# A change to a kernel

A Trainium2 kernel in Tile. Each change is traced through the code before it is run; then its result is given, and at the end why.

## The inputs

From the reference program:

~~~python
D_MODEL = 1024
BATCH = 1
SEQ = 1024
DEPTH = 2
N_MIXERS = 3
CHUNK = 128
NORM_EPS = 1e-6
OUT_SCALE = 0.5
SSD_EXPAND = 2
SSD_DI = SSD_EXPAND * D_MODEL
SSD_HEADDIM = 64
SSD_HEADS = SSD_DI // SSD_HEADDIM
SSD_GROUPS = 8
SSD_STATE = 128
SSD_CONV = 4
SSD_CONV_DIM = SSD_DI + 2 * SSD_GROUPS * SSD_STATE
SSD_IN = SSD_DI + SSD_CONV_DIM + SSD_HEADS
DT_MIN = 0.001
DT_MAX = 0.1
RET_HEADS = 4
RET_DK = D_MODEL // RET_HEADS
RET_DV = 2 * RET_DK
RET_DVTOT = RET_HEADS * RET_DV
RET_THETA = 10000.0
RET_IN = 2 * RET_HEADS * RET_DK + 2 * RET_DVTOT
DSA_HEADS = 16
DSA_HEADDIM = 64
DSA_KV_HEADS = 4
DSA_GQA = DSA_HEADS // DSA_KV_HEADS
DSA_WIDTH = DSA_HEADS * DSA_HEADDIM
IDX_HEADS = 16
IDX_DIM = 64
TOPK_MAX = 256
Q_BLOCK = 128
ROPE_THETA = 500000.0
ROPE_FRACTION = 4
DSA_SPLITS = (DSA_WIDTH, DSA_KV_HEADS * DSA_HEADDIM, DSA_KV_HEADS * DSA_HEADDIM,
              DSA_WIDTH, IDX_HEADS * IDX_DIM, IDX_DIM, IDX_HEADS)
DSA_IN = sum(DSA_SPLITS)
def setup_inputs(seed: int = 0) -> dict:
    key = jax.random.key(seed)
    kx, k0, k1, k2, k3, kf = jax.random.split(key, 6)
    inputs = {
        "x": jax.random.normal(kx, (BATCH, SEQ, D_MODEL), jnp.float32),
        "positions": jnp.broadcast_to(jnp.arange(SEQ, dtype=jnp.int32), (BATCH, SEQ)),
    }
    inputs.update(_ssd_params(k0, "l0_"))
    inputs.update(_ret_params(k1, "l1_"))
    inputs.update(_dsa_params(k2, "l2_"))
    inputs.update(_ssd_params(k3, "l3_"))
    inputs["final_norm"] = _gain(kf, D_MODEL)
    return inputs
def setup_inputs(seed=0):
    import zlib
    import numpy as np
    out = dict(_drawn_inputs(seed))
    spreads = {}
    factors = {'l0_norm': 3.88,
     'l0_conv_b': 3.863,
     'l0_d_skip': 8.0,
     'l0_gnorm': 5.79,
     'l1_norm': 5.175,
     'l1_gnorm': 8.0,
     'final_norm': 2.702}
    for name, (base, spread) in spreads.items():
        noise = np.random.default_rng([zlib.crc32(name.encode()), seed]).standard_normal(out[name].shape)
        drawn = base * np.exp(spread * noise) if base else spread * noise
        out[name] = __import__('jax').numpy.asarray(drawn.astype(out[name].dtype))
    for name, factor in factors.items():
        out[name] = (out[name] * factor).astype(out[name].dtype)
    return out
~~~

## The kernel

This version passes the check below. Parts that the changes do not touch are left out, as marked.

~~~python
import math
from contextlib import ExitStack
from fractions import Fraction
import numpy as np
import concourse.bacc as bacc
import concourse.bass as bass
import concourse.tile as tile
from concourse import mybir
from concourse.bass_utils import run_bass_kernel_spmd
F32 = mybir.dt.float32
F32R = mybir.dt.float32r
I32 = mybir.dt.int32
AF = mybir.ActivationFunctionType
ALU = mybir.AluOpType
PSUM = bass.MemoryType.PSUM
DRAM = bass.MemoryType.DRAM
P = 128
T = 1024
D = 1024
KT = D // P
NC = T // P
HALF = 512
EPS = 1e-6
SSD_G = 8
SSD_H = 32
SSD_HD = 64
RH = 4
DV = 512
MAGIC = 12582912.0
RSQRT_SEED = float(0x5F3759DF)
VO = dict(n0=0, gn0=8, n1=24, gn1=32, fn=48, dsk=56, cw=72, dtb=232, alog=264)
NV = 296
CO = dict(ident=0, tri=128, rowq=256, rowk=288, inv=320)
NCONST = 321
SCRATCH = 1024
LINE = 2048
XS = 1152
PAD = 1952
RPAD = 2016
# ... lines 40 to 44 left out
    for _ in range(count):
# ... lines 46 to 51 left out
        part = (rest // q) * q
# ... lines 53 to 57 left out
def merge(*seqs):
    gens = [[iter(q[0]), q[1], 0, q[2] if len(q) > 2 else 0.5] for q in seqs]
    while gens:
        gens.sort(key=lambda e: (e[2] + e[3]) / e[1])
        e = gens[0]
        try:
            next(e[0])
            e[2] += 1
        except StopIteration:
            gens.pop(0)
def take(gen, n):
    for _ in range(n):
        if next(gen, StopIteration) is StopIteration:
            return
        yield
def urgent(tc, gen):
    while True:
        with tc.high_priority():
            if next(gen, StopIteration) is StopIteration:
                return
        yield
def chain(*gens):
    for g in gens:
        yield from g
def drain(gen):
    for _ in gen:
        pass
def split(nc, hi, lo, src):
    nc.scalar.copy(hi, src)
    nc.vector.tensor_tensor(lo, src, hi.bitcast(F32), ALU.subtract)
class WStream:
    def __init__(self, nc, cx, srcs, ahead, name, pools=None):
        self.nc, self.cx, self.srcs, self.ahead, self.name = nc, cx, srcs, ahead, name
        self.pools = pools or [(cx.gp, 2)]
        self.ring = [pl for pl, n in self.pools for _ in range(n)]
        self.ready, self.next = [], 0
    def prep(self):
# ... lines 95 to 98 left out
        raw = self.cx.gp.tile([P, 1024], F32, tag="raw", bufs=self.cx.rawb, name=f"{self.name}r{i}")
# ... lines 100 to 102 left out
        hi = pool.tile([P, 1024], F32R, tag="whi", bufs=n, name=f"{self.name}h{i}")
        lo = pool.tile([P, 1024], F32R, tag="wlo", bufs=n, name=f"{self.name}l{i}")
        split(nc, hi, lo, raw)
        self.ready.append((hi, lo))
        self.next += 1
    def get(self):
        while len(self.ready) < 1 + self.ahead and self.next < len(self.srcs):
            self.prep()
        return self.ready.pop(0)
def mm3(nc, ps, ahi, alo, bhi, blo, first, last):
    nc.tensor.matmul(ps, ahi, bhi, start=first, stop=False)
    nc.tensor.matmul(ps, ahi, blo, start=False, stop=False)
    nc.tensor.matmul(ps, alo, bhi, start=False, stop=last)
class Layer0:
    def __init__(self, tc, cx):
        self.tc, self.cx, nc = tc, cx, tc.nc
        self.nc = nc
        con = cx.con
        self.es = ExitStack()
        self.ps = self.es.enter_context(tc.tile_pool(name="ps0", bufs=1, space=PSUM))
        self.sb = self.es.enter_context(tc.tile_pool(name="sb0", bufs=1, side="right"))
        self.ident = con[:, CO["ident"] : CO["ident"] + P]
        self.ones, self.ones_r = cx.ones, cx.ones_r
        self.tri = con[:, CO["tri"] : CO["tri"] + P]
        idx = {}
        for g in range(SSD_G):
            for j in range(2):
                idx[("z", g, j)] = 2 * g + j
                idx[("x", g, j)] = 16 + 2 * g + j
            idx[("B", g)] = 32 + g
            idx[("C", g)] = 40 + g
        self.steps = [[("B", 0), ("C", 0), ("x", 0, 0), ("x", 0, 1)]]
        for g in range(SSD_G):
            nxt = [("B", g + 1), ("C", g + 1), ("x", g + 1, 0), ("x", g + 1, 1)] if g + 1 < SSD_G else []
            self.steps.append(nxt + [("z", g, 0), ("z", g, 1)])
        seq = [s for st in self.steps for s in st]
        self.ws = WStream(nc, cx, [cx.w0[idx[s]] for s in seq], 1, "w0")
        self.S = [dict() for _ in range(SSD_G)]
        self.rstd = self.tile([P, T], "rstd", 1, "rstd0")
        self.dt_ps, self.first_banks = {}, []
    def tile(self, shape, tag, bufs, name):
        return self.sb.tile(shape, F32, tag=tag, bufs=bufs, name=name)
    def xtile(self, name):
        return self.cx.xs.tile([P, XS], F32, tag="xs", bufs=8, name=name)
    def load_x(self):
        nc, cx = self.nc, self.cx
        self.xr = [self.tile([P, T], "yT", 4, f"xr{k}") for k in range(4)]
        for i in range(2):
            t = self.tile([P, 2, T], "acb", 2, f"xr{4 + 2 * i}")
            self.xr += [t[:, 0, :], t[:, 1, :]]
        self.hh = [cx.act.tile([P, T], F32R, tag="act", bufs=16, name=f"hh{k}") for k in range(KT)]
        self.hl = [cx.act.tile([P, T], F32R, tag="act", bufs=16, name=f"hl{k}") for k in range(KT)]
    def split_x(self, h):
        nc, cx = self.nc, self.cx
        sl = slice(h * HALF, (h + 1) * HALF)
        if h == 0:
            self.wdt = self.tile([P, KT * SSD_H], "xdt", 2, "wdt")
# ... lines 160 to 179 left out
    def squares(self, h):
        nc, cx = self.nc, self.cx
        sl = slice(h * HALF, (h + 1) * HALF)
        for k in range(KT):
            nc.scalar.activation(self.xr[k][:, sl], self.xr[k][:, sl], AF.Square)
        n = KT
        while n > 1:
            n //= 2
            for k in range(n):
                eng = nc.vector if h and k % 2 == 0 else nc.gpsimd
                eng.tensor_tensor(self.xr[k][:, sl], self.xr[k][:, sl], self.xr[k + n][:, sl], ALU.add)
    def stats(self, h):
        nc, cx = self.nc, self.cx
        sl = slice(h * HALF, (h + 1) * HALF)
        pst = self.ps.tile([P, HALF], F32, tag="pst", bufs=1, name=f"st{h}")
        nc.tensor.matmul(pst, self.ones, self.xr[0][:, sl], start=True, stop=True)
        nc.scalar.activation(self.rstd[:, sl], pst, AF.Ln, scale=1.0 / D, bias=cx.eps)
        nc.scalar.activation(self.rstd[:, sl], self.rstd[:, sl], AF.Exp, scale=-0.5)
    def project(self, w, h, name):
        pt = self.first_banks.pop(0) if self.first_banks else self.cx.mm_tile(name)
        sl = slice(h * HALF, (h + 1) * HALF)
        for k in range(KT):
            ks = slice(k * P, (k + 1) * P)
            mm3(self.nc, pt, w[0][:, ks], w[1][:, ks], self.hh[k][:, sl], self.hl[k][:, sl], k == 0, k == KT - 1)
        return pt
    def dt_project(self, h):
        nc = self.nc
        sl = slice(h * HALF, (h + 1) * HALF)
        pt = self.dt_ps[h] = self.ps.tile([P, HALF], F32, tag="py", bufs=2, name=f"dt{h}")
        for k in range(KT):
            q = k % 4
            nc.tensor.matmul(
                pt[32 * q : 32 * q + 32], self.wdt[:, k * SSD_H : (k + 1) * SSD_H], self.xr[k][:, sl],
                start=k < 4, stop=k >= 4,
            )
    def decay(self):
        nc, cx, vec, ident = self.nc, self.cx, self.cx.vec, self.ident
        W = NC * SSD_H
        dtP = self.tile([P, T], "eab", 2, "dtP")
# ... lines 219 to 221 left out
        pre = self.tile([P, NC, SSD_H], "tof", 2, "dtpre")
# ... lines 223 to 235 left out
        pt = pre.rearrange("p c h -> p (c h)")
        small = lambda nm: self.tile([P, W], nm, 1, nm)
        temp = lambda tag, nm: self.tile([P, W], tag, 2, nm)
# ... lines 239 to 242 left out
        nc.scalar.activation(e, e, AF.Exp, scale=-1.0)
# ... lines 244 to 271 left out
        acT = self.tile([P, 2 * P], "tof", 2, "acT")
# ... lines 273 to 275 left out
        acd = cx.dram.tile([NC * SSD_H, P], F32, name="acd")
# ... lines 277 to 281 left out
        self.mask4 = self.tile([P, P], "mask4", 1, "mask4")
        nc.vector.tensor_scalar(self.mask4, self.tri, 0.25, None, ALU.mult)
        yield
    def conv_unit(self, s):
        nc, cx = self.nc, self.cx
# ... lines 287 to 298 left out
        acc = self.tile([P, T], "acc", 2, f"acc{ci}")
# ... lines 300 to 303 left out
        nc.scalar.activation(o, acc, AF.Tanh, scale=0.5)
# ... lines 305 to 307 left out
    def z_unit(self, s):
        nc = self.nc
        g, j = s[1:]
        ws = self.ws.get()
        w = self.tile([P, T], "w", 2, f"w{g}_{j}")
        for h in range(2):
            pt = self.project(ws, h, f"z{g}_{j}_{h}")
            sl = slice(h * HALF, (h + 1) * HALF)
            th = self.tile([P, HALF], "th", 1, f"tz{g}{j}{h}")
# ... lines 317 to 321 left out
    def units(self, lst):
        for s in lst:
            if s[0] == "z":
                yield from self.z_unit(s)
            else:
                yield from self.conv_unit(s)
    def load_decay(self, g, q):
        nc, st = self.nc, self.S[g]
        tensor, off = self.acd
        acb = st["acb", q] = self.tile([P, 4, 4, P], "acb", 2, f"acb{g}_{q}")
        nc.sync.dma_start(
            acb.rearrange("p c h l -> p c (h l)"),
            bass.AP(
                tensor=tensor, offset=off + (q * 4 * SSD_H + g * 4) * P,
                ap=[[0, P], [SSD_H * P, 4], [1, 4 * P]],
            ),
        )
    def front_pe(self, g, v):
        nc, st, ident = self.nc, self.S[g], self.ident
        BT, CT, X = st[("B",)], st[("C",)], [st[("x", 0)], st[("x", 1)]]
        pa = self.ps.tile([P, 2, 512], F32, tag="pa", bufs=1, name=f"pa{g}_{v}")
        for i in range(2):
            cs = slice((2 * v + i) * P, (2 * v + i + 1) * P)
            for j in range(2):
                nc.tensor.transpose(pa[:, i, j * P : (j + 1) * P], X[j][:, cs], ident)
            nc.tensor.transpose(pa[:, i, 2 * P : 3 * P], BT[:, cs], ident)
            nc.tensor.matmul(pa[:, i, 3 * P :], BT[:, cs], CT[:, cs], start=True, stop=True)
        return pa
    def front(self, g, v, pa):
# ... lines 351 to 358 left out
        bn = self.tile([P, 2, P], "bn", 2, f"bn{g}_{v}")
        cp = nc.scalar.copy(bn[:, :n, :], pa[:, :n, 2 * P : 3 * P])
        xde = self.tile([P, 2, 256], "xde", 2, f"xde{g}_{v}")
        nc.vector.tensor_tensor(hv(xde, n), hv(pa, n), bc(self.wde, n), ALU.mult)
        xdt = self.tile([P, 2, 256], "xdt", 2, f"xdt{g}_{v}")
        nc.vector.tensor_tensor(hv(xdt, 2), hv(pa, 2), bc(self.dth, 2), ALU.mult)
        cbm = self.tile([P, 2, P], "cbm", 2, f"cbm{g}_{v}")
# ... lines 366 to 369 left out
        ce = self.tile([P, 2, 4, P], "eab", 2, f"ce{g}_{v}")
        o = 0 if v else 1
        with tc.issue_after(cp.ins if hasattr(cp, "ins") else cp):
            nc.scalar.activation(ce[:, o:], m[:, o:], AF.Exp)
            for i in range(2):
                col = (2 * v + i) * SSD_H + g * 4
                for h in range(4):
# ... lines 377 to 379 left out
                    )
            nc.scalar.activation(m, m, AF.Exp, scale=-1.0)
        nc.vector.tensor_tensor(m, m, cbm[:, :, None, :].to_broadcast([P, 2, 4, P]), ALU.mult)
        c2 = st[("C",)][:, 2 * v * P : (2 * v + 2) * P].rearrange("p (c l) -> p c l", c=2)
# ... lines 384 to 387 left out
    def visit(self, k):
        nc = self.nc
        g, v = divmod(k, NC // 2)
        nx = divmod(k + 1, NC // 2) if k + 1 < SSD_G * NC // 2 else None
        if v % 2 == 0 and k:
            gq, q = divmod(k // 2 + 1, 2)
            if gq < SSD_G:
                self.load_decay(gq, q)
        if v == 0:
            self.S[g]["yT"] = [self.tile([P, T], "yT", 4, f"yT{g}_{j}") for j in range(2)]
        st = self.S[g]
        xdt, xde, bn, m, ce = self.fr
        X, yT = [st[("x", 0)], st[("x", 1)]], st["yT"]
        hv = lambda t: t.rearrange("p (h d) -> p h d", h=4)
        chunks = (2 * v, 2 * v + 1)
        grow = [c for c in chunks if c < NC - 1]
        before = {}
        pst = self.ps.tile([P, 2, 256], F32, tag="pst", bufs=1, name=f"pst{g}_{v}")
        for i, c in enumerate(grow):
            nc.tensor.matmul(pst[:, i, :], bn[:, i, :], xde[:, i, :], start=True, stop=True)
        state = st.get("state")
        for i, c in enumerate(chunks):
            before[c] = state
            if c not in grow:
                break
            s2 = self.tile([P, 256], "S", 3, f"S{g}_{c}")
            if state is None:
                nc.vector.tensor_copy(s2, pst[:, i, :])
            else:
                col = c * SSD_H + g * 4
                cd = self.cdb[:, col : col + 4].unsqueeze(2).to_broadcast([P, 4, 64])
                nc.gpsimd.tensor_tensor(hv(s2), hv(state), cd, ALU.mult)
                nc.vector.tensor_tensor(s2, s2, pst[:, i, :], ALU.add)
            state = s2
        st["state"] = state
        pa = self.front_pe(*nx) if nx else None
        py = self.ps.tile([P, 2, 2, P], F32, tag="py", bufs=2, name=f"py{g}_{v}")
        for i, c in enumerate(chunks):
            s = before[c]
            for j in range(2):
                out = [py[64 * hh : 64 * hh + 64, j, i, :] for hh in range(2)]
                for hh in range(2):
                    h = 2 * j + hh
                    nc.tensor.matmul(
                        out[hh], xdt[:, i, h * 64 : (h + 1) * 64], m[:, i, h, :], start=True, stop=s is None
                    )
                if s is not None:
                    for hh in range(2):
                        h = 2 * j + hh
                        nc.tensor.matmul(
                            out[hh], s[:, h * 64 : (h + 1) * 64], ce[:, i, h, :], start=False, stop=True
                        )
        cs = slice(2 * v * P, (2 * v + 2) * P)
        for j in range(2):
            nc.vector.scalar_tensor_tensor(
                yT[j][:, cs], X[j][:, cs], self.dsk2[:, 2 * g + j : 2 * g + j + 1],
                py[:, j].rearrange("p c l -> p (c l)"), ALU.mult, ALU.add,
            )
        self.fr = self.front(*nx, pa) if nx else None
    def visits(self):
        for k in range(SSD_G * NC // 2):
            self.visit(k)
            yield
    def norm(self, g, lo, hi):
        nc, cx, st = self.nc, self.cx, self.S[g]
        yT, n, sl = st["yT"], hi - lo, slice(lo, hi)
        for j in range(2):
            nc.vector.tensor_tensor(yT[j][:, sl], yT[j][:, sl], st[("z", j)][:, sl], ALU.mult)
        yield
        sq = [self.tile([P, T], "acc", 2, f"nsq{g}_{j}_{lo}") for j in range(2)]
        for j in range(2):
            nc.scalar.activation(sq[j][:, :n], yT[j][:, sl], AF.Square)
        nc.gpsimd.tensor_tensor(sq[0][:, :n], sq[0][:, :n], sq[1][:, :n], ALU.add)
        yield
        rs = sq[1]
        for b in range(n // HALF):
            bs = slice(b * HALF, (b + 1) * HALF)
            pn = cx.mm_tile(f"pn{g}_{lo}_{b}")
            nc.tensor.matmul(pn, self.ones, sq[0][:, bs], start=True, stop=True)
            nc.scalar.activation(rs[:, bs], pn, AF.Ln, scale=1.0 / 256, bias=cx.eps4)
        nc.scalar.activation(rs[:, :n], rs[:, :n], AF.Exp, scale=-0.5)
        for j in range(2):
            gcol = VO["gn0"] + 2 * g + j
            nc.vector.scalar_tensor_tensor(
                yT[j][:, sl], yT[j][:, sl], cx.vec[:, gcol : gcol + 1], rs[:, :n], ALU.mult, ALU.mult
            )
            nc.sync.dma_start(cx.ysp[2 * g + j][:, sl], yT[j][:, sl])
        yield
    def run(self, tail, start):
        nc, cx = self.nc, self.cx
# ... lines 478 to 482 left out
        fb = self.ps.tile([P, 2, 512], F32, tag="pa", bufs=1, name="fb")
# ... lines 484 to 496 left out
        with self.tc.manual_schedule(engines={mybir.EngineType.PE}):
# ... lines 498 to 511 left out
            for _ in range(2):
                drain(take(u, 2))
                drain(take(vs, 1))
            merge((self.norm(0, 0, T), 4, 1.0), (u, 9), (take(vs, 4), 4, 1.0))
            for g in range(2, SSD_G - 1):
                merge((self.norm(g - 1, 0, T), 4, 1.0), (self.units(self.steps[g + 1]), 12), (take(vs, 4), 4, 1.0))
            g = SSD_G - 1
            start()
            merge((self.norm(g - 1, 0, T), 4), (self.units(self.steps[g + 1]), 4), (take(vs, 2), 2, 1.0))
            nm = self.norm(g, 0, HALF)
            with self.tc.high_priority():
                drain(take(nm, 2))
            drain(take(tail, 2))
            with self.tc.high_priority():
                drain(nm)
            drain(take(vs, 1))
            drain(take(tail, 2))
            drain(vs)
            drain(take(tail, 1))
        merge((self.norm(g, HALF, T), 3), (tail, 1))
        self.es.close()
class OutProj:
    def __init__(self, tc, cx, wsrc, ysrc, name, slots, early, raw, evac, lead=1):
        self.raw = raw
        self.tc, self.cx, self.nc = tc, cx, tc.nc
        self.seq = [(0, d, i) for i in range(2) for d in range(lead)]
        self.seq += [(0, d, i) for d in range(lead, KT) for i in range(2)]
        self.seq += [(1, d, i) for d in range(KT) for i in range(2)]
        self.ws = WStream(tc.nc, cx, [wsrc[d][i] for _, d, i in self.seq], 1, name)
        self.ysrc, self.name, self.slots, self.early, self.evac = ysrc, name, slots, early, evac
        self.ys = {}
    def load(self, h, i, slots=None, raw=None):
        nc, cx = self.nc, self.cx
        if (h, i) in self.ys:
            return
        hs, ls = slots or [self.slots(i)] * 2
        rs = raw or self.raw(h)
        raw = rs[0].tile([P, 2, HALF], F32, tag=rs[1], bufs=rs[2], name=f"{self.name}yr{h}_{i}")
        for j in range(2):
            nc.sync.dma_start(raw[:, j, :], self.ysrc[2 * i + j][:, h * HALF : (h + 1) * HALF])
        hi = hs[0].tile([P, 2, HALF], F32R, tag=hs[1], bufs=hs[2], name=f"{self.name}yh{h}_{i}")
        lo = ls[0].tile([P, 2, HALF], F32R, tag=ls[1], bufs=ls[2], name=f"{self.name}yl{h}_{i}")
        split(nc, hi, lo, raw)
        self.ys[h, i] = (hi, lo)
    def gen(self):
        nc, cx = self.nc, self.cx
        pts = {}
        for h, d, i in self.seq:
            if i == 0:
                pts[d] = cx.mm_tile(f"{self.name}p{h}_{d}")
            pt = pts[d]
            w = self.ws.get()
            for kk in range(8):
                k = 8 * i + kk
                if kk % 2 == 0:
                    for a in range(k // 2, min(k // 2 + 2, 8)):
                        if h or a < 7 or k == 14:
                            self.load(h, a)
                hi, lo = self.ys[h, k // 2]
                ks = slice(kk * P, (kk + 1) * P)
                mm3(nc, pt, w[0][:, ks], w[1][:, ks], hi[:, k % 2, :], lo[:, k % 2, :], k == 0, k == 15)
            if i == 1:
                self.evac(h, d, pt)
                a = d - (KT - 1 - len(self.early))
                if h == 0 and 0 <= a < len(self.early):
                    self.load(1, a, self.early[a])
            yield
class Rope:
    def __init__(self, tc, cx, sb, tmp):
        self.nc, self.cx, self.tmp = tc.nc, cx, tmp
        self.cos = sb.tile([P, T], F32, name="cosT")
        self.sin = sb.tile([P, T], F32, name="sinT")
    def half(self, h):
        nc, cx = self.nc, self.cx
        sl = slice(h * HALF, (h + 1) * HALF)
        t1, t2 = [self.tmp.tile([P, 2, HALF], F32, tag="yraw", bufs=3, name=f"rp{i}_{h}") for i in range(2)]
        ang, na, nb, r = t1[:, 0, :], t1[:, 1, :], t2[:, 0, :], t2[:, 1, :]
        nc.sync.dma_start(r.bitcast(I32), cx.pos[:, sl].to_broadcast([P, HALF]))
        nc.vector.tensor_copy(ang, r.bitcast(I32))
        nc.vector.tensor_scalar(ang, ang, cx.con[:, CO["inv"] : CO["inv"] + 1], None, ALU.mult)
        c = [float(x) for x in two_pi_parts(6, 10)]
        big = 2048.0
        nc.vector.tensor_scalar(na, ang, 1.0 / (2 * math.pi * big), MAGIC, ALU.mult, ALU.add)
        nc.vector.tensor_scalar(na, na, MAGIC, big, ALU.subtract, ALU.mult)
        step = lambda n, v, src: nc.vector.scalar_tensor_tensor(r, n, -v, src, ALU.mult, ALU.add)
        src = ang
        for i in range(6):
            step(na, c[i], src)
            src = r
        yield
        nc.vector.tensor_scalar(nb, r, 1.0 / (2 * math.pi), MAGIC, ALU.mult, ALU.add)
        nc.vector.tensor_scalar(nb, nb, MAGIC, None, ALU.subtract)
        order = [(na, 0), (na, 1), (na, 2), (nb, 0), (na, 3), (na, 4), (nb, 2), (na, 5), (na, 6), (nb, 4), (na, 7),
                 (na, 8), (na, 9), (nb, 6)]
        src = ang
        for n, i in order:
            step(n, c[i] if n is na else c[i] + c[i + 1], src)
            src = r
            if i == 2:
                yield
        lim = 3.1415925
        nc.vector.tensor_scalar(r, r, lim, -lim, ALU.min, ALU.max)
        nc.scalar.activation(self.sin[:, sl], r, AF.Sin)
        nc.scalar.activation(r, r, AF.Abs)
        nc.scalar.activation(self.cos[:, sl], r, AF.Sin, scale=-1.0, bias=cx.halfpi)
        yield
class Layer1:
    def __init__(self, tc, cx):
        self.tc, self.cx, self.nc = tc, cx, tc.nc
        self.ident = cx.con[:, CO["ident"] : CO["ident"] + P]
        self.ones = cx.ones
        self.tri = cx.con[:, CO["tri"] : CO["tri"] + P]
        self.h, self.acc = {}, {}
    def take_h(self, h, d, pt):
        nc, cx = self.nc, self.cx
        sl = slice(h * HALF, (h + 1) * HALF)
        res = cx.tp.tile([P, HALF], F32, tag="res", bufs=2, name=f"res{h}_{d}")
        nc.sync.dma_start(res, cx.xT[d][:, sl])
        nc.vector.tensor_tensor(res, res, pt, ALU.add)
        nc.sync.dma_start(cx.h1d[d][:, sl], res)
        gain = cx.vec[:, VO["n1"] + d : VO["n1"] + d + 1]
        pool, tag, bufs = (cx.xs, "xs", 8) if h == 0 and d < 4 else (self.hpool, "h1", 12)
        ht = pool.tile([P, 2, HALF], F32R, tag=tag, bufs=bufs, name=f"h1_{h}_{d}")
        nc.scalar.activation(ht[:, 0, :], res, AF.Copy, scale=gain)
        nc.vector.scalar_tensor_tensor(ht[:, 1, :], res, gain, ht[:, 0, :].bitcast(F32), ALU.mult, ALU.subtract)
        self.h[h, d] = ht
        sq = cx.tp.tile([P, HALF], F32, tag="sq", bufs=2, name=f"hsq{h}_{d}")
        nc.scalar.activation(sq, res, AF.Square)
        if d:
            nc.vector.tensor_tensor(sq, sq, self.acc[h], ALU.add)
        self.acc[h] = sq
    def stats(self, h):
        nc, cx = self.nc, self.cx
        sl = slice(h * HALF, (h + 1) * HALF)
        rs = self.acc[h]
        pst = cx.mm_tile(f"hst{h}")
        nc.tensor.matmul(pst, self.ones, rs, start=True, stop=True)
        nc.scalar.activation(rs, pst, AF.Ln, scale=1.0 / D, bias=cx.eps)
        nc.scalar.activation(rs, rs, AF.Exp, scale=-0.5)
        for t in (self.rope.cos, self.rope.sin):
            nc.vector.tensor_tensor(t[:, sl], t[:, sl], rs, ALU.mult)
        yield
        pt = cx.mm_tile(f"hrt{h}")
        for i in range(4):
            nc.tensor.transpose(pt[:, i * P : (i + 1) * P], rs[:, i * P : (i + 1) * P], self.ident)
        nc.vector.tensor_copy(
            self.rnat[:, 4 * h : 4 * h + 4], pt.rearrange("p (i l) -> p i l", i=4)[:, :, 0]
        )
        yield
    def start(self):
        tc, cx = self.tc, self.cx
        self.es = ExitStack()
        self.ps = self.es.enter_context(tc.tile_pool(name="psL", bufs=1, space=PSUM))
        self.sb = self.es.enter_context(tc.tile_pool(name="sbL", bufs=1, reuse_waits="tile"))
        self.es.enter_context(tc.tile_pool(name="spad", bufs=1)).tile([P, 48], F32, name="spad")
        self.gB = self.es.enter_context(tc.tile_pool(name="gB", bufs=1, reuse_waits="tile"))
        seq = []
        for h in range(RH):
            seq += [cx.w1qk[4 * h + i] for i in range(4)]
            seq += [cx.w1g[4 * h + i] for i in range(4)]
            seq += [cx.w1v[4 * h + i] for i in range(4)]
        self.ws = WStream(self.nc, cx, seq, 1, "w1", [(cx.gp, 2), (self.gB, 3)])
    def tile(self, shape, tag, bufs, name, dt=F32):
        return self.sb.tile(shape, dt, tag=tag, bufs=bufs, name=name)
    def qk_unit(self, hd, which, dst):
        nc = self.nc
        w = [self.ws.get(), self.ws.get()]
        for h in range(2):
            sl = slice(h * HALF, (h + 1) * HALF)
            pp = []
            for j in range(2):
                pt = self.cx.mm_tile(f"{which}{hd}_{h}_{j}")
                for k in range(KT):
                    ks = slice(k * P, (k + 1) * P)
                    ht = self.h[h, k]
                    mm3(nc, pt, w[j][0][:, ks], w[j][1][:, ks], ht[:, 0, :], ht[:, 1, :], k == 0, k == KT - 1)
                pp.append(pt)
                if j == 0:
                    yield
            o = self.cx.xs.tile([P, 2, HALF], F32, tag="xs", bufs=8, name=f"{which}r{hd}_{h}")
            cos, sin = self.rope.cos[:, sl], self.rope.sin[:, sl]
            for j in range(2):
                t1 = self.cx.tp.tile([P, HALF], F32, tag="res", bufs=2, name=f"rt{which}{hd}{h}{j}")
                nc.vector.tensor_tensor(o[:, j, :], pp[j], cos, ALU.mult)
                nc.vector.tensor_tensor(t1, pp[1 - j], sin, ALU.mult)
                nc.vector.tensor_tensor(o[:, j, :], o[:, j, :], t1, ALU.add if j else ALU.subtract)
            dst.append(o)
            yield
    def block(self, ws, t, name):
        pt = self.cx.mm_tile(name)
        h, i = divmod(t, 4)
        ts = slice(i * P, (i + 1) * P)
        for k in range(KT):
            ht = self.h[h, k]
            w = ws[k // 2]
            ns = slice((k % 2) * HALF, (k % 2 + 1) * HALF)
            mm3(self.nc, pt, ht[:, 0, ts], ht[:, 1, ts], w[0][:, ns], w[1][:, ns], k == 0, k == KT - 1)
            if k == 3:
                yield None
        yield pt
    def head(self, hd, tail=None):
        nc, cx = self.nc, self.cx
        Q, K, G, V = [], [], [], {}
        yield from self.qk_unit(hd, "q", Q)
        yield from self.qk_unit(hd, "k", K)
        ws = [self.ws.get() for _ in range(4)]
        for t in range(NC):
            for pt in self.block(ws, t, f"g{hd}_{t}"):
                if pt is not None:
                    sg = self.tile([P, DV], "sg", 9, f"sg{hd}_{t}")
                    nc.scalar.activation(sg, pt, AF.Silu, scale=self.rnat[:, t : t + 1])
                    G.append(sg)
                yield
        ws = [self.ws.get() for _ in range(4)]
        def v_block(t):
            for pt in self.block(ws, t, f"v{hd}_{t}"):
                if pt is not None:
                    vh = self.tile([P, DV], "vh", 2, f"vh{hd}_{t}", F32R)
                    vl = self.tile([P, DV], "vl", 2, f"vl{hd}_{t}", F32R)
                    r = self.rnat[:, t : t + 1]
                    nc.scalar.activation(vh, pt, AF.Copy, scale=r)
                    nc.vector.scalar_tensor_tensor(vl, pt, r, vh.bitcast(F32), ALU.mult, ALU.subtract)
                    V[t] = (vh, vl)
                yield
        yield from v_block(0)
        fr = self.front(hd, 0, Q, K)
        st = {}
        for c in range(NC):
            nxt = v_block(c + 1) if c + 1 < NC else iter(())
            if next(nxt, 0) is None:
                yield
            nf = self.front(hd, c + 1, Q, K) if c + 1 < NC else None
            self.back(hd, c, fr, V, G, st)
            fr = nf
            drain(nxt)
            if tail is not None and c >= NC - 2:
                drain(take(tail, 2))
            yield
    def front(self, hd, c, Q, K):
        nc, cx, ident = self.nc, self.cx, self.ident
        h, i = divmod(c, 4)
        cs = slice(i * P, (i + 1) * P)
        kt, qt = K[h], Q[h]
        rowk = cx.con[:, CO["rowk"] + hd * NC + c : CO["rowk"] + hd * NC + c + 1]
        pk = self.ps.tile([P, 512], F32, tag="pk", bufs=1, name=f"pk{hd}_{c}")
        kn = None
        if c < NC - 1:
            for j in range(2):
                nc.tensor.transpose(pk[:, j * P : (j + 1) * P], kt[:, j, cs], ident)
        for j in range(2):
            nc.tensor.matmul(pk[:, 256:384], kt[:, j, cs], qt[:, j, cs], start=j == 0, stop=j == 1)
        if c < NC - 1:
            kh = self.tile([P, 256], "kh", 2, f"kh{hd}_{c}", F32R)
            kl = self.tile([P, 256], "kl", 2, f"kl{hd}_{c}", F32R)
            nc.scalar.activation(kh, pk[:, :256], AF.Copy, scale=rowk)
            nc.vector.scalar_tensor_tensor(kl, pk[:, :256], rowk, kh.bitcast(F32), ALU.mult, ALU.subtract)
            kn = (kh, kl)
        sc = self.tile([P, P], "sc", 2, f"sc{hd}_{c}")
        nc.vector.scalar_tensor_tensor(sc, pk[:, 256:384], rowk, self.tri, ALU.mult, ALU.mult)
        sh = self.tile([P, P], "sh", 2, f"sh{hd}_{c}", F32R)
        sl = self.tile([P, P], "sl", 2, f"sl{hd}_{c}", F32R)
        split(nc, sh, sl, sc)
        qs = None
        if c:
            qh = self.tile([P, 2, P], "qh", 2, f"qh{hd}_{c}", F32R)
            ql = self.tile([P, 2, P], "ql", 2, f"ql{hd}_{c}", F32R)
# ... lines 778 to 780 left out
    def back(self, hd, c, fr, V, G, st):
        nc, cx = self.nc, self.cx
# ... lines 783 to 785 left out
        po = self.ps.tile([P, DV], F32, tag="po", bufs=1, name=f"po{hd}_{c}")
        mm3(nc, po, sc[0], sc[1], vh, vl, True, c == 0)
        if c:
            sh, sl = st["S"]
            for j in range(2):
                mm3(nc, po, qs[0][:, j, :], qs[1][:, j, :], sh[:, j, :], sl[:, j, :], False, j == 1)
        if c < NC - 1:
            pS = self.ps.tile([P, 2, DV], F32, tag="S", bufs=1, name=f"pS{hd}_{c}")
            for j in range(2):
                mm3(
                    nc, pS[:, j, :], kn[0][:, j * P : (j + 1) * P], kn[1][:, j * P : (j + 1) * P], vh, vl,
                    True, True,
                )
            sh = self.tile([P, 2, DV], "Sh", 1, f"Sh{hd}_{c}", F32R)
            sl = self.tile([P, 2, DV], "Sl", 1, f"Sl{hd}_{c}", F32R)
            if c == 0:
                sf = st["f"] = self.tile([P, 2, DV], "Sf", 1, f"Sf{hd}")
                nc.vector.tensor_copy(sf, pS)
            else:
                sf = st["f"]
                nc.vector.tensor_tensor(sf, sf, pS, ALU.add)
            split(nc, sh, sl, sf)
            st["S"] = (sh, sl)
        o2 = self.tile([P, DV], "o2", 2, f"o2_{hd}_{c}")
        one = lambda n, dt=F32: self.tile([P, 1], n, 2, f"{n}{hd}_{c}", dt)
        ss, hv, y, t, iv = one("ss"), one("hv"), one("y"), one("tt"), one("iv", I32)
        nc.scalar.activation(o2, po, AF.Square, scale=rowq, accum_out=ss)
        nc.vector.tensor_scalar(ss, ss, 1.0 / DV, EPS, ALU.mult, ALU.add)
        nc.vector.tensor_scalar(iv, ss.bitcast(I32), 1, None, ALU.arith_shift_right)
        nc.vector.tensor_scalar(y.bitcast(I32), iv, -1.0, RSQRT_SEED, ALU.mult, ALU.add)
        nc.vector.tensor_scalar(hv, ss, -0.5, None, ALU.mult)
        for _ in range(3):
            nc.vector.scalar_tensor_tensor(t, y, hv, y, ALU.mult, ALU.mult)
            nc.vector.scalar_tensor_tensor(y, t, 1.5, y, ALU.add, ALU.mult)
        nc.vector.tensor_tensor(y, y, rowq, ALU.mult)
        nc.vector.scalar_tensor_tensor(o2, po, y, G[c], ALU.mult, ALU.mult)
        pr = self.ps.tile([P, 4, P], F32, tag="pr", bufs=1, name=f"pr{hd}_{c}")
        for i in range(4):
            nc.tensor.transpose(pr[:, i, :], o2[:, i * P : (i + 1) * P], self.ident)
        oT = self.tile([P, 4, P], "oT", 2, f"oT{hd}_{c}")
        gn = cx.vec[:, VO["gn1"] + 4 * hd : VO["gn1"] + 4 * hd + 4]
        nc.vector.tensor_tensor(oT, pr, gn.unsqueeze(2).to_broadcast([P, 4, P]), ALU.mult)
        for i in range(4):
            nc.sync.dma_start(cx.osp[4 * hd + i][:, c * P : (c + 1) * P], oT[:, i, :])
class Final:
    def __init__(self, tc, cx, sb, outT):
        self.nc, self.cx, self.sb, self.outT = tc.nc, cx, sb, outT
        self.acc, self.keep, self.last = {}, {}, {}
        self.ones = cx.ones
    def evac(self, h, d, pt):
        nc, cx = self.nc, self.cx
        sl = slice(h * HALF, (h + 1) * HALF)
        r = self.sb.tile([P, HALF], F32, tag="sg", bufs=9, name=f"h2_{h}_{d}")
        nc.sync.dma_start(r, cx.h1d[d][:, sl])
        nc.vector.tensor_tensor(r, r, pt, ALU.add)
        self.keep[h, d] = r
        sq = cx.tp.tile([P, HALF], F32, tag="sq", bufs=2, name=f"fsq{h}_{d}")
        nc.scalar.activation(sq, r, AF.Square)
        gain = cx.vec[:, VO["fn"] + d : VO["fn"] + d + 1]
        nc.scalar.activation(r, r, AF.Copy, scale=gain)
        if h and d == KT - 2:
            self.cx.tc.keep_in_program_order(
                nc.scalar.preload_act_table_set("natural_log_exp_and_others")
            )
        if d == KT - 1:
            self.last[h] = sq
            return
        if d:
            nc.vector.tensor_tensor(sq, sq, self.acc[h], ALU.add)
        self.acc[h] = sq
    def norm(self, h):
        nc, cx = self.nc, self.cx
        sl = slice(h * HALF, (h + 1) * HALF)
        pst = cx.mm_tile(f"fst{h}")
        nc.tensor.matmul(pst, self.ones, self.acc[h], start=True, stop=False)
        nc.tensor.matmul(pst, self.ones, self.last[h], start=False, stop=True)
        rs = cx.tp.tile([P, HALF], F32, tag="res", bufs=2, name=f"frs{h}")
        nc.scalar.activation(rs, pst, AF.Ln, scale=1.0 / D, bias=cx.eps)
        nc.scalar.activation(rs, rs, AF.Exp, scale=-0.5)
        for k in range(KT):
            r = self.keep[h, k]
            nc.vector.tensor_tensor(r, r, rs, ALU.mult)
            (nc.sync if k % 2 else nc.scalar).dma_start(self.outT[k][:, sl], r)
def body(tc, aps):
    nc = tc.nc
    cx = Ctx()
    cx.tc = tc
    cx.xT, cx.w0, cx.pos = aps["xT"], aps["w0"], aps["pos"]
    cx.wdt = aps["wdt"]
    cx.w1qk, cx.w1g, cx.w1v = aps["w1qk"], aps["w1g"], aps["w1v"]
    with ExitStack() as es:
        cpool = es.enter_context(tc.tile_pool(name="cpool", bufs=1))
        cx.gp = es.enter_context(tc.tile_pool(name="gp", bufs=1))
        cx.dram = es.enter_context(tc.tile_pool(name="dram", bufs=1, space=DRAM))
        cx.mm = es.enter_context(tc.tile_pool(name="mm", bufs=1, space=PSUM))
        cx.mm_tile = lambda name: cx.mm.tile([P, HALF], F32, tag="mm", bufs=3, name=name)
        cx.tp = es.enter_context(tc.tile_pool(name="tp", bufs=1))
        cx.rawb = 2
        cx.vec = cpool.tile([P, NV], F32, name="vec")
        cx.con = cpool.tile([P, NCONST], F32, name="con")
        nc.sync.dma_start(cx.vec, aps["vec"])
        cx.con_src = aps["con"]
        cx.ones_r = cpool.tile([P, P], F32R, name="ones_r")
        cx.ones = cx.ones_r.bitcast(F32)
        nc.gpsimd.memset(cx.ones, 1.0)
        cst = cpool.tile([P, 3], F32, name="cst")
        cpool.tile([P, PAD // 4], F32, name="pad")
        for i, (nm, v) in enumerate((("eps", EPS), ("eps4", 4 * EPS), ("halfpi", math.pi / 2))):
            nc.gpsimd.memset(cst[:, i : i + 1], v)
            setattr(cx, nm, cst[:, i : i + 1])
        cx.ysp = [cx.dram.tile([P, T], F32, name=f"ysp{k}") for k in range(16)]
        cx.osp = [cx.dram.tile([P, T], F32, name=f"osp{k}") for k in range(16)]
        cx.h1d = [cx.dram.tile([P, T], F32, name=f"h1d{k}") for k in range(KT)]
        rpad = es.enter_context(tc.tile_pool(name="rpad", bufs=1, side="right"))
        rpad.tile([P, RPAD // 4], F32, name="rpad")
        cx.xs = es.enter_context(tc.tile_pool(name="xs", bufs=1, side="right"))
        act_es = ExitStack()
        cx.act = act_es.enter_context(tc.tile_pool(name="actp", bufs=1))
        l0 = Layer0(tc, cx)
        l1 = Layer1(tc, cx)
        op0 = OutProj(tc, cx, aps["w0o"], cx.ysp, "o0", lambda i: (cx.act, "act", 16), [], lambda h: (l0.sb, "yT", 4), l1.take_h, 3)
        g0 = op0.gen()
        def start():
            slot = (cx.xs, "xs", 8)
            for i in range(2):
                op0.load(0, i, (slot, slot), (cx.gp, "raw", 2))
        l0.run(take(g0, 6), start)
        hpool = es.enter_context(tc.tile_pool(name="hp", bufs=1, side="right", reuse_waits="tile"))
        with tc.tile_pool(name="tmp0", bufs=1, side="right", reuse_waits="tile") as tmp:
            l1.hpool = hpool
            l1.rnat = hpool.tile([P, P], F32, name="rnat")
            l1.rope = rope = Rope(tc, cx, hpool, tmp)
            slot = (tmp, "early", 2)
            op0.early = [(slot, slot)]
            op0.raw = lambda h: (tmp, "yraw", 3)
            merge((take(g0, 7), 7), (rope.half(0), 3))
            drain(take(g0, 5))
            merge((take(g0, 4), 4), (l1.stats(0), 2))
            merge((take(g0, 6), 6), (rope.half(1), 3))
            drain(g0)
        act_es.close()
        l1.start()
        hd = l1.head(0)
        merge((take(hd, 3), 3), (l1.stats(1), 2))
        drain(hd)
        for i in range(1, RH - 1):
            drain(l1.head(i))
        fin = Final(tc, cx, l1.sb, aps["outT"])
        xs, h1, sg = (cx.xs, "xs", 8), (hpool, "h1", 12), (l1.sb, "Sf", 1)
        op1 = OutProj(
            tc, cx, aps["w1o"], cx.osp, "o1", lambda i: xs if i < 2 else h1,
            [(xs, (l1.sb, "Sh", 1)), (xs, (l1.sb, "Sl", 1))], lambda h: xs, fin.evac,
        )
        g1 = op1.gen()
        drain(l1.head(RH - 1, g1))
        drain(take(g1, 14))
        drain(take(g1, 2))
        fin.norm(0)
        drain(g1)
        fin.norm(1)
        l1.es.close()
def pack(i):
    f = np.float32
    g = {k: np.asarray(v) for k, v in i.items()}
    out = {}
    out["xT"] = np.ascontiguousarray(g["x"][0].T).reshape(KT, P, T)
    out["pos"] = np.ascontiguousarray(g["positions"])
    w = g["l0_w_in"].reshape(KT, P, -1)
    wp = w[:, :, :6144].reshape(KT, P, 48, P).transpose(2, 1, 0, 3)
    out["w0"] = np.ascontiguousarray(wp).reshape(48, P, KT * P)
    out["wdt"] = np.ascontiguousarray(w[:, :, 6144:].transpose(1, 0, 2)).reshape(P, KT * SSD_H)
    for name, src in (("w0o", "l0_w_out"), ("w1o", "l1_w_out")):
        out[name] = np.ascontiguousarray(
            g[src].reshape(2, 8, P, 8, P).transpose(3, 0, 2, 1, 4)
        ).reshape(8, 2, P, 1024)
    w = g["l1_w_in"]
    qk = w[:, :2048].reshape(KT, P, 2, RH, 2, P).transpose(3, 2, 4, 1, 0, 5)
    out["w1qk"] = np.ascontiguousarray(qk).reshape(16, P, KT * P)
    for name, at in (("w1v", 2048), ("w1g", 4096)):
        blk = w[:, at : at + 2048].reshape(4, 2, P, RH, DV).transpose(3, 0, 2, 1, 4)
        out[name] = np.ascontiguousarray(blk).reshape(16, P, 2 * DV)
    v = np.zeros((P, NV), f)
    def put(name, a):
        v[:, VO[name] : VO[name] + a.shape[1]] = a
    cols = lambda a: a.reshape(-1, P).T
    put("n0", cols(g["l0_norm"]))
    put("gn0", cols(g["l0_gnorm"]))
    put("n1", cols(g["l1_norm"]))
    put("gn1", cols(g["l1_gnorm"]))
    put("fn", cols(g["final_norm"]))
    put("dsk", cols(np.repeat(g["l0_d_skip"], SSD_HD)))
    cwb = np.concatenate([g["l0_conv_w"], g["l0_conv_b"][None]], 0)
    put("cw", cwb.reshape(5, 32, P).transpose(2, 1, 0).reshape(P, 160))
    put("dtb", np.broadcast_to(g["l0_dt_bias"], (P, SSD_H)))
    put("alog", np.broadcast_to(g["l0_a_log"], (P, SSD_H)))
    out["vec"] = v
    con = np.zeros((P, NCONST), f)
    con[:, CO["ident"] : CO["ident"] + P] = np.eye(P)
    con[:, CO["tri"] : CO["tri"] + P] = np.triu(np.ones((P, P)))
    lg = np.log1p(-np.exp2(-5.0 - np.arange(RH))).astype(f).astype(np.float64)
    t = np.arange(T).reshape(NC, P).T
    for h in range(RH):
        con[:, CO["rowq"] + h * NC : CO["rowq"] + (h + 1) * NC] = np.exp((t + 1) * lg[h])
        con[:, CO["rowk"] + h * NC : CO["rowk"] + (h + 1) * NC] = np.exp(-(t + 1) * lg[h]) / 16.0
    frac = (np.arange(P, dtype=f) / f(P - 1)).astype(np.float64)
    con[:, CO["inv"]] = f(1.0) / (10000.0 ** frac).astype(f)
    out["con"] = con
    return out
def kernel(**inputs):
    arrays = pack(inputs)
    nc = bacc.Bacc("TRN2", target_bir_lowering=False, num_devices=1, dynamic_dma_scratch_size=SCRATCH)
    aps = {
        k: nc.dram_tensor(k, a.shape, mybir.dt.from_np(a.dtype), kind="ExternalInput").ap()
        for k, a in arrays.items()
    }
    aps["outT"] = nc.dram_tensor("outT", (KT, P, T), F32, kind="ExternalOutput").ap()
    with tile.TileContext(nc, schedule_with_timeline_sim=True) as tc:
        body(tc, aps)
    if not nc.is_finalized():
        nc.finalize()
    r = run_bass_kernel_spmd(nc, [arrays], core_ids=[0])
    outT = r.results[0]["outT"].reshape(D, T)
    return np.ascontiguousarray(outT.T)[None]
~~~

## The check

Each version is built for the chip and then run in the instruction-level simulator with its race detector on. The run must end, and the outputs must be finite and agree with the reference within bounds. A version can fail by a data race, a semaphore race, a deadlock, NaN or inf, wrong values, a read of memory that it has not written, or a refusal by the build. The simulator fills memory that was never written with NaN and refuses most reads of bytes that still belong to an earlier tile. Tile gives a tile its slot at its first write; tiles of one tag take their slots in the order in which the code first writes them, while other ready work may be reordered; a deadlock over slots is found when the kernel is built.

## Change 1, to the kernel above

~~~diff
--- before.py
+++ after.py
@@ -531,8 +531,8 @@
         merge((self.norm(g, HALF, T), 3), (tail, 1))
         self.es.close()
 class OutProj:
-    def __init__(self, tc, cx, wsrc, ysrc, name, slots, early, raw, evac, lead=1):
-        self.raw = raw
+    def __init__(self, tc, cx, wsrc, ysrc, name, slots, early, raw, evac, lead=1, finish=None):
+        self.raw, self.finish = raw, finish
         self.tc, self.cx, self.nc = tc, cx, tc.nc
         self.seq = [(0, d, i) for i in range(2) for d in range(lead)]
         self.seq += [(0, d, i) for d in range(lead, KT) for i in range(2)]
@@ -553,29 +553,46 @@
         lo = ls[0].tile([P, 2, HALF], F32R, tag=ls[1], bufs=ls[2], name=f"{self.name}yl{h}_{i}")
         split(nc, hi, lo, raw)
         self.ys[h, i] = (hi, lo)
+    def part(self, h, d, i, pt, w, cols):
+        for kk in range(8):
+            k = 8 * i + kk
+            if kk % 2 == 0:
+                for a in range(k // 2, min(k // 2 + 2, 8)):
+                    if h or a < 7 or k == 14:
+                        self.load(h, a)
+            hi, lo = self.ys[h, k // 2]
+            ks = slice(kk * P, (kk + 1) * P)
+            mm3(
+                self.nc, pt[:, cols], w[0][:, ks], w[1][:, ks], hi[:, k % 2, cols], lo[:, k % 2, cols],
+                k == 0, k == 15,
+            )
     def gen(self):
         nc, cx = self.nc, self.cx
         pts = {}
+        whole = slice(0, HALF)
         for h, d, i in self.seq:
+            if self.finish and h and d == KT - 1:
+                break
             if i == 0:
                 pts[d] = cx.mm_tile(f"{self.name}p{h}_{d}")
             pt = pts[d]
-            w = self.ws.get()
-            for kk in range(8):
-                k = 8 * i + kk
-                if kk % 2 == 0:
-                    for a in range(k // 2, min(k // 2 + 2, 8)):
-                        if h or a < 7 or k == 14:
-                            self.load(h, a)
-                hi, lo = self.ys[h, k // 2]
-                ks = slice(kk * P, (kk + 1) * P)
-                mm3(nc, pt, w[0][:, ks], w[1][:, ks], hi[:, k % 2, :], lo[:, k % 2, :], k == 0, k == 15)
+            self.part(h, d, i, pt, self.ws.get(), whole)
             if i == 1:
-                self.evac(h, d, pt)
+                self.evac(h, d, pt, whole)
                 a = d - (KT - 1 - len(self.early))
                 if h == 0 and 0 <= a < len(self.early):
                     self.load(1, a, self.early[a])
             yield
+        if self.finish:
+            ws = [self.ws.get() for _ in range(2)]
+            for q in range(2):
+                cols = slice(q * 256, (q + 1) * 256)
+                pt = cx.mm_tile(f"{self.name}p1_{KT - 1}_{q}")
+                for i in range(2):
+                    self.part(1, KT - 1, i, pt, ws[i], cols)
+                self.evac(1, KT - 1, pt, cols)
+                self.finish(cols)
+                yield
 class Rope:
     def __init__(self, tc, cx, sb, tmp):
         self.nc, self.cx, self.tmp = tc.nc, cx, tmp
@@ -622,7 +639,7 @@
         self.ones = cx.ones
         self.tri = cx.con[:, CO["tri"] : CO["tri"] + P]
         self.h, self.acc = {}, {}
-    def take_h(self, h, d, pt):
+    def take_h(self, h, d, pt, cols):
         nc, cx = self.nc, self.cx
         sl = slice(h * HALF, (h + 1) * HALF)
         res = cx.tp.tile([P, HALF], F32, tag="res", bufs=2, name=f"res{h}_{d}")
@@ -830,42 +847,42 @@
 class Final:
     def __init__(self, tc, cx, sb, outT):
         self.nc, self.cx, self.sb, self.outT = tc.nc, cx, sb, outT
-        self.acc, self.keep, self.last = {}, {}, {}
+        self.acc, self.keep, self.sq = {}, {}, {}
         self.ones = cx.ones
-    def evac(self, h, d, pt):
+    def evac(self, h, d, pt, cols):
         nc, cx = self.nc, self.cx
         sl = slice(h * HALF, (h + 1) * HALF)
-        r = self.sb.tile([P, HALF], F32, tag="sg", bufs=9, name=f"h2_{h}_{d}")
-        nc.sync.dma_start(r, cx.h1d[d][:, sl])
-        nc.vector.tensor_tensor(r, r, pt, ALU.add)
-        self.keep[h, d] = r
-        sq = cx.tp.tile([P, HALF], F32, tag="sq", bufs=2, name=f"fsq{h}_{d}")
-        nc.scalar.activation(sq, r, AF.Square)
+        if (h, d) not in self.keep:
+            r = self.keep[h, d] = self.sb.tile([P, HALF], F32, tag="sg", bufs=9, name=f"h2_{h}_{d}")
+            nc.sync.dma_start(r, cx.h1d[d][:, sl])
+            self.sq[h] = cx.tp.tile([P, HALF], F32, tag="sq", bufs=2, name=f"fsq{h}_{d}")
+        r, sq = self.keep[h, d], self.sq[h]
+        nc.vector.tensor_tensor(r[:, cols], r[:, cols], pt[:, cols], ALU.add)
+        nc.scalar.activation(sq[:, cols], r[:, cols], AF.Square)
         gain = cx.vec[:, VO["fn"] + d : VO["fn"] + d + 1]
-        nc.scalar.activation(r, r, AF.Copy, scale=gain)
+        nc.scalar.activation(r[:, cols], r[:, cols], AF.Copy, scale=gain)
         if h and d == KT - 2:
             self.cx.tc.keep_in_program_order(
                 nc.scalar.preload_act_table_set("natural_log_exp_and_others")
             )
         if d == KT - 1:
-            self.last[h] = sq
             return
         if d:
             nc.vector.tensor_tensor(sq, sq, self.acc[h], ALU.add)
         self.acc[h] = sq
-    def norm(self, h):
-        nc, cx = self.nc, self.cx
-        sl = slice(h * HALF, (h + 1) * HALF)
-        pst = cx.mm_tile(f"fst{h}")
-        nc.tensor.matmul(pst, self.ones, self.acc[h], start=True, stop=False)
-        nc.tensor.matmul(pst, self.ones, self.last[h], start=False, stop=True)
-        rs = cx.tp.tile([P, HALF], F32, tag="res", bufs=2, name=f"frs{h}")
-        nc.scalar.activation(rs, pst, AF.Ln, scale=1.0 / D, bias=cx.eps)
-        nc.scalar.activation(rs, rs, AF.Exp, scale=-0.5)
+    def norm(self, h, cols):
+        nc, cx = self.nc, self.cx
+        out = slice(h * HALF + cols.start, h * HALF + cols.stop)
+        pst = cx.mm_tile(f"fst{h}_{cols.start}")
+        nc.tensor.matmul(pst[:, cols], self.ones, self.acc[h][:, cols], start=True, stop=False)
+        nc.tensor.matmul(pst[:, cols], self.ones, self.sq[h][:, cols], start=False, stop=True)
+        rs = cx.tp.tile([P, HALF], F32, tag="res", bufs=2, name=f"frs{h}_{cols.start}")
+        nc.scalar.activation(rs[:, cols], pst[:, cols], AF.Ln, scale=1.0 / D, bias=cx.eps)
+        nc.scalar.activation(rs[:, cols], rs[:, cols], AF.Exp, scale=-0.5)
         for k in range(KT):
             r = self.keep[h, k]
-            nc.vector.tensor_tensor(r, r, rs, ALU.mult)
-            (nc.sync if k % 2 else nc.scalar).dma_start(self.outT[k][:, sl], r)
+            nc.vector.tensor_tensor(r[:, cols], r[:, cols], rs[:, cols], ALU.mult)
+            (nc.sync if k % 2 else nc.scalar).dma_start(self.outT[k][:, out], r[:, cols])
 def body(tc, aps):
     nc = tc.nc
     cx = Ctx()
@@ -934,15 +951,14 @@
         xs, h1, sg = (cx.xs, "xs", 8), (hpool, "h1", 12), (l1.sb, "Sf", 1)
         op1 = OutProj(
             tc, cx, aps["w1o"], cx.osp, "o1", lambda i: xs if i < 2 else h1,
-            [(xs, (l1.sb, "Sh", 1)), (xs, (l1.sb, "Sl", 1))], lambda h: xs, fin.evac,
+            [(xs, (l1.sb, "Sh", 1)), (xs, (l1.sb, "Sl", 1))], lambda h: xs, fin.evac, 1, lambda cols: fin.norm(1, cols),
         )
         g1 = op1.gen()
         drain(l1.head(RH - 1, g1))
         drain(take(g1, 14))
         drain(take(g1, 2))
-        fin.norm(0)
+        fin.norm(0, slice(0, HALF))
         drain(g1)
-        fin.norm(1)
         l1.es.close()
 def pack(i):
     f = np.float32
~~~

### Trace

1. The diff, hunk by hunk.
   - `OutProj.__init__` gains `finish=None`, stored beside `self.raw`.
   - The eight-step `kk` loop moves into `part(h, d, i, pt, w, cols)`, which slices the PSUM tile and `hi`/`lo` by `cols`.
   - `gen` calls `part` with `whole = slice(0, HALF)`. With `finish` set it breaks at h=1, d=7 and does that block as two 256-column passes, each with its own `mm` tile, an `evac` and a `finish`.
   - `take_h` gains `cols`.
   - `Final.evac` works by `cols` and creates `r` (tag `sg`, 9 slots) and `sq` (tag `sq`, 2 slots) only on the first call for (h, d). `self.last` becomes `self.sq`.
   - `Final.norm(h, cols)` slices `pst` (`mm`), `rs` (`res`), `acc`, `sq`, `keep` and the output columns.
   - `body` passes `1, lambda cols: fin.norm(1, cols)`, calls `fin.norm(0, slice(0, HALF))` and drops the old `fin.norm(1)`.

2. Signatures. `op0` is built with `lead` 3 and no `finish`, so `if self.finish and h and d == KT - 1` is false on all 32 of its steps. `self.evac(h, d, pt, whole)` reaches `take_h(self, h, d, pt, cols)`, which ignores `cols` and uses the whole tile, as written. For `op1` the positional tail after `fin.evac` is `1` for `lead` and the lambda for `finish`. Every call matches its signature.

3. Are the step counts that `body` relies on still true? For `op1`, `seq` has 16 entries with h=0 and 16 with h=1. The last head takes 2 at c=6 and 2 at c=7; then 14 and 2 make 20. That covers all of h=0 and (1,0,0) to (1,1,1). `drain(g1)` then runs d=2 to 6 (10 steps), breaks at (1,7,0), and runs the two passes. The break drops exactly (1,7,0) and (1,7,1), which the new block makes up. `norm(1, ...)` is called for both halves inside `drain(g1)`, before `l1.es.close()`.

4. Weights. `get` preps until two are ready and then pops one. At (1,6,1) it preps index 30, for (1,7,0). The first `self.ws.get()` of the new block preps index 31 and pops 30; the second finds `next` equal to 32 and pops 31. Both pairs are live through both passes. Can two `whi` and two `wlo` slots hold that? `op1` uses the default `[(cx.gp, 2)]`, and nothing is prepped after index 31, so no later tile asks for either slot. The order of the preps is unchanged as well. There is no slot wait that cannot be met. The lines left out of `prep` choose and load the source and set `pool` and `n`.

5. Input tiles. `part` calls `self.load(1, a)` again in each pass, but `if (h, i) in self.ys: return` ends it, since all eight pairs were loaded by (1,0,1). No new tile arises. The `hi`/`lo` tiles keep their slots until pass 1 has read them, and nothing after that asks for `xs` or `h1`.

6. The sliced matmuls. Pass 0 writes `pt[:, 0:256]` from `hi[:, k % 2, 0:256]`: 128 by 256 F32R moving, 128 by 128 stationary, 256 fp32 in one bank. Pass 1 uses a new tile and columns 256 to 511, so byte 1024 to 2047 of its bank. For k=0, i=0 the first matmul has `start=True`, and k=15 ends with `stop=True`; the middle, k=8 at i=1, has neither. Could pass 1's start clear pass 0's partial sum? By the Trainium skill's page on PSUM, `first_mm` clears the bits of the whole 2 KiB bank on the quadrants written. The two passes are separate tiles of tag `mm`, so separate banks when both are live, and pass 0's group is complete before its tile is released. The sums are kept.

7. Is the unwritten half of each bank read? `evac` reads `pt[:, cols]` with the same `cols` as the pass that wrote. `norm` writes `pst[:, cols]` with two matmuls, start then accumulate, and Ln reads `pst[:, cols]`. `rs` is written and read only at `cols`. For q=1 that is 256:512 in each case. No NaN column is touched.

8. `evac` at (1,7). On q=0, (1,7) is not in `keep`, so `r` is loaded whole by one DMA from `cx.h1d[7][:, 512:1024]` and `self.sq[1]` becomes `fsq1_7`. The add, Square and Copy touch 0:256. On q=1 the key exists; the same `r` still holds raw h1 in 256:512, because every write on q=0, the norm's multiply included, was cut to 0:256. The add is thus applied once to each column, and the gain once.

9. Do `self.sq` and `self.acc` carry what `last` and `acc` carried? For d below 7, `sq` gets `acc` added (if d is not 0) and becomes `acc`. At d=7 the function returns early, so `acc[1]` stays `fsq1_6`, the sum of d=0 to 6, and `sq[1]` is `fsq1_7`. `norm` adds both through the ones matmul. For h=0, `sq[0]` is `fsq0_7`; the calls `evac(1,0)` and `evac(1,1)` before `norm(0, ...)` write `sq[1]` only. The sums are complete: 8 squares per column.

10. Slots of `sq`, `sg` and `res`. `fsq0_6` and `fsq0_7` fill both `sq` slots until `norm(0)`; `fsq1_0` is coded earlier and must wait for them. Does that close a cycle? `norm(0)` needs its `mm` tile `fst0`, after `p1_0` and `p1_1`. `h2_1_0` takes the ninth `sg` slot, so `p1_0` is drained by its add without `sq`; `p1_1` may hold a bank while `h2_1_1` waits for `h2_0_0`. `fst0` still has a bank, and `norm(0)` depends only on h=0 data, so it runs and frees both tags. Moving the `sq` tile() call ahead of the add changes nothing, since the slot comes at the first write. Later, `fsq1_7` takes the slot of `fsq1_5`, dead once `fsq1_6` has absorbed it. `frs1_0` and `frs1_256` fit the two `res` slots.

11. `mm` order at the end: `p1_6`, `p1_7_0`, `fst1_0`, `p1_7_1`, `fst1_256`. `p1_7_1` may not be written first before `fst1_0`, whose second matmul needs Square of pass 0, which needs only `p1_7_0`. Each tile depends on earlier ones, so the three slots rotate and the cost is at most a stall of TensorE.

12. Engine neighbours. ACT now sees Ln, Exp and four DMA issues of pass 0 in front of pass 1's Square and Copy. Those DMAs wait on VectorE multiplies by `rs`, which wait on Exp; pass 1's add waits on TensorE only. No chain returns to its start. The table preload at d=6 precedes all of these, and Square and Copy already ran after it before the change.

13. Overlap of stores and pass 1. The pass 0 stores read `r[:, 0:256]` and write `outT[k][:, 512:768]`; pass 1 writes `r[:, 256:512]` and stores to 768:1024. These bytes are disjoint in SBUF and DRAM. The multiply of pass 0 on r7 follows its gain Copy through the tile dependency.

14. Weighing. No fault was found. The riskiest new access is the second visit to `r` and `sq` of (1,7) while pass 0's normalisation uses the same tiles; it is closed by `r, sq = self.keep[h, d], self.sq[h]` with every access cut to `cols`. A residual risk is the builder's handling of half-written tiles. The forecast is that the version passes.

Verdict before the run: it passes the check (chance of passing: 93 in 100).

### Result

The version passed the check. It also gave the right result on a Trainium2 chip.

## Why change 1 passed

A near version deadlocked:

~~~text
DeadlockException: Deadlock detected!
Tile h2_1_1_12845 (needed by I-12846, InstDMACopy from kernel.py::857) is waiting for a slot of tag 'sg' of pool 'sbL' (bufs=9); all of that tag's slots are held by h2_0_0_12140, h2_0_1_12247, h2_0_2_12315, h2_0_3_12383, h2_0_4_12451, h2_0_5_12519, h2_0_6_12594, h2_0_7_12669, h2_1_0_12778.
Tile o1p1_3_12942 (needed by I-12949, InstMatmult from kernel.py::113) is waiting for a slot of tag 'mm' of pool 'mm' (bufs=3); all of that tag's slots are held by fst0_0_12852, o1p1_1_12784, o1p1_2_12874.
[cut]
~~~

From that version to this one:

~~~diff
--- before.py
+++ after.py
@@ -848,5 +848,5 @@
     def __init__(self, tc, cx, sb, outT):
         self.nc, self.cx, self.sb, self.outT = tc.nc, cx, sb, outT
-        self.acc, self.keep = {}, {}
+        self.acc, self.keep, self.sq = {}, {}, {}
         self.ones = cx.ones
     def evac(self, h, d, pt, cols):
@@ -856,6 +856,6 @@
             r = self.keep[h, d] = self.sb.tile([P, HALF], F32, tag="sg", bufs=9, name=f"h2_{h}_{d}")
             nc.sync.dma_start(r, cx.h1d[d][:, sl])
-            self.sq = cx.tp.tile([P, HALF], F32, tag="sq", bufs=2, name=f"fsq{h}_{d}")
-        r, sq = self.keep[h, d], self.sq
+            self.sq[h] = cx.tp.tile([P, HALF], F32, tag="sq", bufs=2, name=f"fsq{h}_{d}")
+        r, sq = self.keep[h, d], self.sq[h]
         nc.vector.tensor_tensor(r[:, cols], r[:, cols], pt[:, cols], ALU.add)
         nc.scalar.activation(sq[:, cols], r[:, cols], AF.Square)
@@ -876,5 +876,5 @@
         pst = cx.mm_tile(f"fst{h}_{cols.start}")
         nc.tensor.matmul(pst[:, cols], self.ones, self.acc[h][:, cols], start=True, stop=False)
-        nc.tensor.matmul(pst[:, cols], self.ones, self.sq[:, cols], start=False, stop=True)
+        nc.tensor.matmul(pst[:, cols], self.ones, self.sq[h][:, cols], start=False, stop=True)
         rs = cx.tp.tile([P, HALF], F32, tag="res", bufs=2, name=f"frs{h}_{cols.start}")
         nc.scalar.activation(rs[:, cols], pst[:, cols], AF.Ln, scale=1.0 / D, bias=cx.eps)
~~~

The riskiest place is `fin.norm(0, slice(0, HALF))`. It runs after 20 `op1` steps, when `evac(1, 0)` and `evac(1, 1)` have already been coded. `self.sq[h]` keeps it right: `norm(0)` reads `fsq0_7`, which is h=0 data.

The near version held one `self.sq`, so by then it named `fsq1_1`. The `fst0_0` group then needed `fsq1_1`, whose Square needs `h2_1_1`. The message shows `h2_1_1` waiting for `sg`, with all nine slots held by `h2_0_0` to `h2_0_7` and `h2_1_0`. The eight h=0 tiles are freed only after `norm(0)` multiplies and stores them, and that needs `fst0_0`. The cycle closes. `fst0_0`, `o1p1_1` and `o1p1_2` fill the three `mm` slots, so `o1p1_3` waits too. The message prints the held slots; the read of `fsq1_1` comes from the code.

The deciding rule, from the code and the message: a tile that must be read before a slot can be freed must not wait for that slot, either itself or through what it is computed from. The kernel before the change kept `self.last[h]`, keyed by half.

The 256-column passes hold because each `evac` and `norm` access is cut to `cols` and `r` is loaded once.

The trace in hindsight. Steps 9 and 10 decided it: `sq[0]` stays `fsq0_7`, and "`norm(0)` depends only on h=0 data", exactly what the near version broke. Step 10's slot count matches the message.

Step 11, "which needs only `p1_7_0`": that Square also needs `r` from the `cx.h1d[7]` DMA and a `sq` slot. Step 12, "pass 1's add waits on TensorE only": it also reads that DMA's bytes and runs on VectorE, a strict FIFO queue where pass 0's multiplies may stand ahead. Neither adds a cycle.

The pass settles the doubt about half-written tiles for this build, and the chip run gave the right result. Step 4 states what the left-out lines of `prep` do, which the printed code does not show.

To carry over. When per-half state is merged into one attribute or re-keyed, check which tile a deferred consumer names after later calls have run, and whether that tile waits for slots the consumer must free.
